# A change to a kernel

A Trainium2 kernel in raw Bass. Each change is traced through the code before it is run; then its result is given, and at the end why.

## The inputs

From the reference program:

~~~python
D_MODEL = 1024
BATCH = 1
SEQ = 256
DEPTH = 2
PLE_DIM = 256
DIFF_HEADS = 8
DIFF_HEAD_DIM = 64
DIFF_V_DIM = 2 * DIFF_HEAD_DIM
MLA_HEADS = 8
MLA_Q_RANK = 384
MLA_KV_RANK = 256
MLA_NOPE_DIM = 64
MLA_ROPE_DIM = 32
MLA_V_DIM = 64
ROPE_THETA = 10000.0
REL_BUCKETS = 32
REL_MAX_DIST = 128
DENSE_FF = 2816
N_EXPERTS = 8
TOP_K = 2
EXPERT_FF = 3584
EXPERT_BLOCK = 128
Q_BLOCK = 128
EPS = 1e-5
DEEPNORM_ALPHA = (2.0 * DEPTH) ** 0.25
DEEPNORM_BETA = (8.0 * DEPTH) ** -0.25
N_DENSE = (DEPTH + 1) // 2
N_MOE = DEPTH // 2
DIFF_Q_COLS = DIFF_HEADS * 2 * DIFF_HEAD_DIM
DIFF_K_COLS = DIFF_HEADS * 2 * DIFF_HEAD_DIM
DIFF_V_COLS = DIFF_HEADS * DIFF_V_DIM
GATE_COLS = 2 * D_MODEL
IN_SIZES = (DIFF_Q_COLS, DIFF_K_COLS, DIFF_V_COLS, MLA_Q_RANK, MLA_KV_RANK, MLA_ROPE_DIM, GATE_COLS)
IN_SPLIT_IDX = [sum(IN_SIZES[:j + 1]) for j in range(len(IN_SIZES) - 1)]
IN_COLS = sum(IN_SIZES)
GRID_W = 64
EPS_2 = 1e-6
A_HEADS = 8
A_KV_HEADS = 2
A_HEAD_DIM = 64
A_BLOCK = 128
def setup_inputs(seed=0):
    out = dict(first_inputs(seed))
    for name, value in second_inputs(seed + 1).items():
        if name != "x":
            out[name + "_2"] = value
    return out
def setup_inputs(seed=0):
    import zlib
    import numpy as np
    out = dict(_drawn_inputs(seed))
    spreads = {}
    factors = {'b_gate': 4.847,
     'diff_subln_g': 3.43,
     'mla_q_norm_g': 4.995,
     'mla_kv_norm_g': 7.088,
     'q_norm_g_2': 8.0,
     'k_norm_g_2': 8.0}
    for name, (base, spread) in spreads.items():
        noise = np.random.default_rng([zlib.crc32(name.encode()), seed]).standard_normal(out[name].shape)
        drawn = base * np.exp(spread * noise) if base else spread * noise
        out[name] = jnp.asarray(drawn.astype(out[name].dtype))
    for name, factor in factors.items():
        out[name] = (out[name] * factor).astype(out[name].dtype)
    return out
~~~

## The kernel

This version passes the check below. Parts that the changes do not touch are left out, as marked.

~~~python
import math
from contextlib import ExitStack
from dataclasses import dataclass
import concourse.bass as bass
from concourse import mybir
from concourse.alu_op_type import AluOpType as ALU
F32 = mybir.dt.float32
F32R = mybir.dt.float32r
I32 = mybir.dt.int32
I16 = mybir.dt.int16
ACT = mybir.ActivationFunctionType
AX = mybir.AxisListType
# ... lines 13 to 18 left out
ALL = slice(None)
# ... lines 20 to 41 left out
    def up(self, name, *keys, by=1):
        if name not in self.sems:
            self.sems[name] = self.new(name)
        self.n[name] = self.n.get(name, 0) + by
        for key in keys:
            self.found[key] = (self.sems[name], self.n[name])
        return self.sems[name], by
    def at(self, *key):
        if self.known is None:
            return None, 0
        return self.known[key]
    def counted(self):
        self.known, self.found, self.n = self.found, {}, {}
class Memory:
    def __init__(self, nc, ctx):
        self.nc, self.serial = nc, 0
        t = lambda name, shape, dt=F32, c=ctx, side=None: self.new(name, shape, dt, c, side)
        hl = lambda name, shape, c, side=None: (self.new(name + "h", shape, F32R, c, side),
                                                self.new(name + "l", shape, F32R, c, side))
        self.ps = [ctx.enter_context(nc.psum_tensor(f"ps{i}", [128, 1024], F32)) for i in range(4)]
# ... lines 62 to 65 left out
        self.xT = hl("xT", [128, 8, 256], ctx, "right")
        self.ident = t("ident", [128, 128])
# ... lines 68 to 140 left out
    def moe(self, t, hl, c):
        self.y1 = t("y", [128, 2, 1024], F32, c)
        with ExitStack() as c0:
            self.gate, self.mask = t("gate", [128, 2, 8], F32, c0), t("mask", [128, 2, 8], F32, c0)
# ... lines 145 to 151 stand in the diff
                self.pf1, self.pTe1, self.gE1, self.gP1 = self.ple(t, hl, c1)
                self.lgt, self.rv = t("lgt", [128, 2, 8], F32, c1), t("rv", [128, 8], F32, c1)
# ... lines 154 to 159 stand in the diff
            self.gm, self.odn = t("gm", [128, 4, 2, 512], F32, c0), t("odn", [128, 2, 8, 64], F32, c0)
            with ExitStack() as c1:
# ... lines 162 to 197 left out
        self.S = [t(f"S{k}", [128, 2, 4, 64], F32, c) for k in range(2)]
        self.u, self.dwT, self.qdT = two("u", [128, 512]), two("wT", [128, 4, 128]), two("qdT", [128, 4, 128])
        self.R, self.W, self.Q = two("R", [128, 8, 128]), two("W", [128, 2, 512]), two("Q", [128, 512])
# ... lines 201 to 206 left out
    def __init__(self, stage, x, W, form, kt, n0, w, needs=()):
        self.stage, self.x, self.form, self.kt, self.n0, self.w, self.needs = stage, x, form, kt, n0, w, needs
# ... lines 209 to 213 left out
class Plan:
    def __init__(self, a, m, lead=True):
        self.a, self.m, self.slot, self.gemms, self.order = a, m, {}, {}, []
# ... lines 217 to 239 left out
    def mixer(self, i):
        a, m = self.a, self.m
        W = a["w_in"][i]
# ... lines 243 to 247 left out
        for cb in range(2):
# ... lines 249 to 286 left out
        for cb in (2, 3, 0, 1):
            job += self.gemm(("g", i, cb), "gate", m.xT, W, "a", 8, 3744 + 512 * cb, 512, xt)
        for cb in range(2):
# ... lines 290 to 306 left out
        for cb in range(2):
# ... lines 308 to 311 left out
        for cb in range(2):
# ... lines 313 to 316 left out
    def ffn(self, i):
# ... lines 318 to 320 left out
        for cb in range(2):
# ... lines 322 to 326 left out
        if i == 0:
            o += pg[0] + pg[1]
            for cb in range(6):
                for nm, W in (("w1", a["dense_w1"][0]), ("w3", a["dense_w3"][0])):
                    o += self.gemm((nm, cb), "ffn", m.xT, W, "b", 8, 512 * cb, min(512, 2816 - 512 * cb), xt)
            for cb in range(2):
                o += self.gemm(("w2", cb), "ffn", m.hT, a["dense_w2"][0], "a", 22, 512 * cb, 512,
                               [("hT", c) for c in range(6)])
# ... lines 335 to 366 stand in the diff
        o += [("rms", f"n{l}")]
        xt = [("xT", f"n{l}", 1)]
# ... lines 369 to 393 left out
        for cb in range(2):
            o += self.gemm(("od", l, cb), "merge2", m.obT3, a["w_o_dn_2"][l], "a", 4, 512 * cb, 512, [("odT", l)])
        o += [("mdT", l, 0), ("mdT", l, 1)]
        for cb in range(2):
# ... lines 398 to 434 left out
        for cb in range(6):
# ... lines 436 to 444 left out
class Engine:
    def __init__(self, k, e):
        self.e, self.p, self.m, self.a, self.c = e, k.plan, k.m, k.a, k.counts
        self.at = k.counts.at
        self.prev, self.next_unit, self.tiles = None, 0, 2
    def up(self, name, *keys):
        sem, by = self.c.up(name, *keys)
        self.prev = (sem, self.c.n[name])
        return sem, by
# ... lines 454 to 458 left out
    def psum(self, *key):
        return self.m.ps[self.p.slot[key]]
    def run(self):
        order, j = self.p.order, 0
# ... lines 463 to 500 left out
        self.prev, self.next_unit = state
class Tensor(Engine):
# ... lines 503 to 511 left out
    def fill(self, key, *free):
        s = min((s for s in range(4) if s not in self.open), key=lambda s: self.used[s])
        self.touch(s)
        for f in self.free[s]:
            self.e.wait_ge(*self.at(*f))
        self.free[s] = free
        self.p.slot[key] = s
        return self.m.ps[s]
# ... lines 520 to 526 left out
    def do(self, step):
        what, a = step[0], step[1:]
# ... lines 529 to 580 left out
        elif what == "pT":
            self.e.wait_ge(*self.at("ld", "pf", a[0]))
            self.turned("ple", self.m.pf if a[0] == 0 else self.m.pf1, ("pT",) + a, 0, 2)
        elif what == "count":
# ... lines 585 to 592 stand in the diff
            self.scatter(*a)
        elif what == "ctr":
# ... lines 595 to 607 left out
        elif what in ("dd", "de", "kq", "gram", "qkT", "t0", "lq", "lu", "du", "s1", "s2"):
# ... lines 609 to 628 left out
        ps, (xh, xl) = self.psum(*g), G.x
# ... lines 630 to 646 left out
    def unit(self, g, j):
# ... lines 648 to 653 left out
        (xh, xl), kt, last = G.x, G.kt, j == len(G.units) - 1
# ... lines 655 to 658 left out
        ps = self.psum(*g)
# ... lines 660 to 693 left out
        else:
            tiles = reversed(range(self.tiles)) if G.form == "m" else range(2)
            if early:
# ... lines 697 to 706 left out
                tiles = ()
# ... lines 708 to 733 left out
        ps = self.fill(key, key)
# ... lines 735 to 742 left out
            self.tile("ln", self.m.hrm, tag, t, ("rms", tag, t, 0), ("rms", tag, t, 1))
        elif tag != "f1":
            self.tile("ln", self.m.x, tag, t, *([("ld", "x", t)] * 2 if tag == "x0" else [("ln", tag, t, c) for c in range(2)]))
    def tile(self, stage, src, tag, t, *ready):
        ps = self.fill(("xT", tag, t), ("xT", tag, t))
        self.awake(ps, {("n0", 0): 12, ("f20", 1): 3, ("f21", 1): 3}.get((tag, t), 0))
        for c in range(2):
            self.e.wait_ge(*self.at(*ready[c]))
            for k in range(4 * c, 4 * c + 4):
                ins = self.e.transpose(ps[:, k * 128:k * 128 + 128], src[:, t, k * 128:k * 128 + 128], self.m.ident[:, :])
            ins.then_inc(*self.up("turned_" + stage, ("full", "xT", tag, t, c)))
# ... lines 754 to 758 left out
        ps = self.fill(key, key)
# ... lines 760 to 765 left out
        e, m, key = self.e, self.m, ("far", i)
        ps = self.fill(key, ("bias", i))
# ... lines 768 to 780 left out
        e, m, ps = self.e, self.m, self.psum("far", i)
# ... lines 782 to 800 left out
        ps = self.fill(("ms", i, hp), ("ms", i, hp))
# ... lines 802 to 810 left out
        ps = self.fill(key, key)
# ... lines 812 to 818 left out
        ps = self.fill(("mp", i, hp), ("ob", i, hp))
# ... lines 820 to 832 left out
        ps = self.fill(("ds", i, h), ("ds", i, h))
# ... lines 834 to 841 left out
        ps = self.fill(("dv", i, h), ("oa", i, h))
# ... lines 843 to 849 left out
        ps = self.psum("dv", i, h)
# ... lines 851 to 856 left out
        ins = e.matmul(ps[:, 512:640], m.wT[:, b, 256:384], v(0), start=True, stop=True)
        ins.then_inc(*self.up("mm_diff", ("full", "dv", i, h)))
        self.close("dv", i, h)
    def counts(self):
# ... lines 861 to 867 stand in the diff
    def open_expert(self, g):
        G, u = self.p.gemms[g], self.p.unit[g, 0]
        ps, (xh, xl), w = self.fill(g, ("ev",) + g), G.x, G.w
# ... lines 871 to 878 left out
    def count_tokens(self):
        e, m = self.e, self.m
        ps = self.fill(("pos",), ("cnt",))
        e.wait_ge(*self.at("mask"))
        e.wait_ge(*self.at("ld", "tri"))
        e.matmul(ps[:, 0:8], m.tri[:, 0, :], m.mask[:, 0, :], start=True, stop=True)
        e.matmul(ps[:, 8:16], m.tri[:, 1, :], m.mask[:, 0, :], start=True, stop=False)
        e.matmul(ps[:, 8:16], m.tri[:, 0, :], m.mask[:, 1, :], start=False, stop=True)
# ... lines 887 to 905 stand in the diff
        for s in range(2):
            for q in range(2):
                o = s * 256 + q * 128
                ins = e.transpose(ps[:, o:o + 128], m.selg[:, q, s * 128:s * 128 + 128], m.ident[:, :])
        ins.then_inc(*self.up("turned_moe", ("full", "turn", ex)))
    def across(self, ex, cb):
        e, m = self.e, self.m
        ps = self.fill(("ac", ex, cb), ("hTe", ex, cb))
# ... lines 914 to 919 left out
    def scatter(self, ex, cb):
        e, m = self.e, self.m
        ps = self.fill(("sc", ex, cb), ("y", ex, cb))
        e.wait_ge(*self.at("selgT", ex))
        e.wait_ge(*self.at("ev", "e2", ex, cb))
# ... lines 925 to 931 left out
        key = ("ctr", l, j)
        ps = self.fill(key, key)
# ... lines 934 to 941 left out
        ps = self.fill(("gTq", l), ("gTq", l))
# ... lines 943 to 948 left out
        ps = self.fill(("gTk", l), ("gTk", l))
# ... lines 950 to 958 left out
        ps = self.fill(("gs", l, hp), ("gexp", l, hp))
# ... lines 960 to 967 left out
        ps = self.fill(("gp", l, hp), ("ob2", l, hp))
# ... lines 969 to 978 left out
        if what in ("dd", "de", "kq", "gram", "qkT"):
# ... lines 980 to 984 left out
    def delta_front(self, what, l, t=0, d=0):
        e, m = self.e, self.m
        key = (what, l, t, d) if what in ("de", "qkT") else (what, l, t) if what != "dd" else (what, l)
# ... lines 988 to 1044 left out
        key = (what,) + a
# ... lines 1046 to 1076 left out
        ps = self.fill(("u", l, step), ("u", l, step, 1))
# ... lines 1078 to 1094 left out
    def delta_scan(self, what, l, step, n):
        e, m, N = self.e, self.m, (l, step, n)
        first, S = step == 0 and n == 0, m.S[n % 2]
        rows = [slice(64 * (n ^ d), 64 * (n ^ d) + 64) for d in range(2)]
        half = lambda h: slice(64 * (h % 2), 64 * (h % 2) + 64)
# ... lines 1100 to 1129 left out
        ps = self.fill(("s2",) + N, ("S",) + N)
# ... lines 1131 to 1148 left out
def half(k):
# ... lines 1150 to 1152 left out
def bands(ps, n=2):
    return ps[:, :].rearrange("p (t n) -> p t n", t=n)
# ... lines 1155 to 1164 left out
class Scalar(Engine):
# ... lines 1166 to 1173 left out
    def high(self, stage, key, src, dst):
        self.e.wait_ge(*self.at("full", *key))
        self.e.activation(dst, src, ACT.Copy).then_inc(*self.up("hi_" + stage, ("hiT",) + key))
# ... lines 1177 to 1183 left out
    def do(self, step):
        e, m, what, a = self.e, self.m, step[0], step[1:]
# ... lines 1186 to 1236 left out
        elif what == "gates":
            c = slice(2 * a[1], 2 * a[1] + 2)
            e.wait_ge(*self.at("ev", "g", a[0], 2 * a[1] + 1))
            e.activation(m.g[:, c], m.g[:, c], ACT.Sigmoid).then_inc(*self.up("a_gate", ("gate",) + a))
# ... lines 1241 to 1248 left out
        elif what == "pT":
            dst = m.pTe if a[0] == 0 else m.pTe1
# ... lines 1251 to 1270 stand in the diff
                .then_inc(*self.up("a_moe", ("selgT", a[0])))
        elif what == "across":
# ... lines 1273 to 1275 left out
            e.activation(m.hTe[0][:, 4 * cb:4 * cb + 4, 0:n], bands(self.psum("ac", ex, cb), 4)[:, :, 0:n], ACT.Copy) \
                .then_inc(*self.up("a_moe", ("hiT", "hTe", ex, cb)))
# ... lines 1278 to 1285 left out
        elif what == "sig":
# ... lines 1287 to 1289 left out
            e.activation(m.sgd, m.cv[a[1]][:, :, :], ACT.Sigmoid).then_inc(*self.up("a_conv", ("tsg",) + a))
        elif what == "ctr":
            e.wait_ge(*self.at("full", "ctr", *a))
            e.activation(m.qkv[:, a[1]], bands(self.psum("ctr", *a)), ACT.Copy).then_inc(*self.up("a_conv", ("ctr",) + a))
# ... lines 1294 to 1311 left out
        elif what in ("dd", "de", "kq", "qkT", "t0", "lq", "du", "s2"):
# ... lines 1313 to 1330 left out
    def product(self, g, G):
# ... lines 1332 to 1340 left out
        ps = self.psum(*g)
# ... lines 1342 to 1344 left out
        if nm in ("q", "k"):
            dst = m.qT if nm == "q" else m.kT
# ... lines 1347 to 1350 left out
        elif nm in ("cq", "ck"):
            dst = m.cq if nm == "cq" else m.ck
# ... lines 1353 to 1363 left out
        elif nm == "w1":
            if g[1]:
                e.wait_ge(*self.at("ev", "w3", g[1] - 1))
            e.activation(m.sgm[:, 0:2 * G.w], ps[:, 0:2 * G.w], ACT.Sigmoid).then_inc(*self.up("a_ffn", ("sgm", g[1])))
        elif nm == "pp":
            gP = m.gP if g[1] == 0 else m.gP1
            e.activation(gP[:, :, g[2], :], bands(ps), ACT.Copy).then_inc(*self.up("a_ple", ("ev",) + g))
        elif nm == "pg":
            if g[2]:
                e.wait_ge(*self.at("py", g[1], 0))
            e.activation(m.gE[:, :, :], bands(ps), ACT.Sigmoid).then_inc(*self.up("a_ple", ("ev",) + g))
        elif nm == "pr":
            c, o = g[1], 8 if g[1] == 0 else 0
            if c == 0:
                e.activation(m.lgt[:, :, :], bands(ps)[:, :, 0:8], ACT.Copy).then_inc(*self.up("a_route", ("logits",)))
            else:
                e.wait_ge(*self.at("py", 1, c - 1))
            e.activation(m.gE1[:, :, o:THIRD], bands(ps)[:, :, o:THIRD], ACT.Sigmoid).then_inc(*self.up("a_ple", ("ev",) + g))
        elif nm == "e1":
            ex, cb = g[1:]
# ... lines 1384 to 1395 stand in the diff
            e.activation(m.cin[g[2] % 2][:, :, 2:258], bands(ps, 4), ACT.Copy).then_inc(*self.up("a_conv", ("ev",) + g))
        elif nm == "zb":
            zr, k = m.odn[:, :, :, :].rearrange("p t h n -> p t (h n)"), g[2]
            if k == 0:
                e.activation(m.bd[:, :, :], bands(ps)[:, :, 0:32], ACT.Copy).then_inc(*self.up("a_beta", ("bdv", g[1])))
# ... lines 1401 to 1404 left out
        elif nm == "gm":
            e.activation(m.gm[:, (g[2] + 2) % 4], bands(ps), ACT.Sigmoid).then_inc(*self.up("a_gate2", ("ev",) + g))
# ... lines 1407 to 1409 left out
        elif nm == "ka":
            pv = ps[:, :].rearrange("p (t h n) -> p t h n", t=2, n=64)
            e.activation(m.qk[:, :, 8:10, :], pv[:, :, 0:2, :], ACT.Copy)
            e.activation(m.va[:, :, :, :], pv[:, :, 2:4, :], ACT.Copy).then_inc(*self.up("a_grid", ("ev",) + g))
# ... lines 1414 to 1457 left out
    def heads(self, stage, key, dst, h0, hc, dk):
        self.e.wait_ge(*self.at("full", *key))
        self.e.activation(dst[:, h0:h0 + hc, :],
                          self.psum(*key)[0:dk, 0:hc * 256].rearrange("p (h n) -> p h n", h=hc), ACT.Copy) \
            .then_inc(*self.up("a_" + stage, key))
    def soft(self, stage, s, mx, sm, b, parts, ready, key, src=None):
        src = s[:, b] if src is None else src
# ... lines 1465 to 1470 left out
        ins.then_inc(*self.up("a_" + stage, key))
    def layernorm(self, tag):
# ... lines 1473 to 1477 left out
        self.root(("ln", tag, 1))
        if tag in JOINT.values():
# ... lines 1480 to 1490 stand in the diff
        if tag == "n0":
            for t in range(2):
# ... lines 1493 to 1507 left out
    def squares(self, t):
        for c in range(2):
            self.e.wait_ge(*self.at("ln", "f1", t, c))
# ... lines 1511 to 1560 left out
    def copy(self, full, key, dst, o, n, parts=0):
        src = self.psum(*full)[:, o:o + n]
# ... lines 1563 to 1565 left out
class Vector(Engine):
# ... lines 1567 to 1573 left out
    def low(self, stage, key, src, dst, sl, *keys):
        self.e.wait_ge(*self.at("hiT", *key))
        self.e.tensor_tensor(dst[1][sl], src, dst[0][sl].bitcast(F32), ALU.subtract) \
            .then_inc(*self.up("lo_" + stage, key, *keys))
    def rsqrt(self, key, dst, src, scale, eps, post=1.0):
# ... lines 1579 to 1586 left out
    def do(self, step):
        e, m, what, a = self.e, self.m, step[0], step[1:]
# ... lines 1589 to 1649 left out
        elif what == "pT":
            self.low("ple", ("pT",) + a, bands(self.psum("pT", *a), 4)[:, 0:2, :], m.pTe if a[0] == 0 else m.pTe1,
# ... lines 1652 to 1659 stand in the diff
        elif what == "route":
            self.route()
        elif what == "count":
# ... lines 1663 to 1680 stand in the diff
            self.low("moe", ("hTe", ex, cb), bands(self.psum("ac", ex, cb), 4)[:, :, 0:n], m.hTe,
                     (ALL, slice(4 * cb, 4 * cb + 4), slice(0, n)))
        elif what == "scatter" and a != (7, 1):
            yy = m.y1[:, :, 512 * a[1]:512 * a[1] + 512]
            e.wait_ge(*self.prev)
            e.wait_ge(*self.at("full", "sc", *a))
            e.tensor_tensor(yy, yy, bands(self.psum("sc", *a)), ALU.add).then_inc(*self.up("d_moe", ("y",) + a))
# ... lines 1688 to 1740 left out
        elif what in ("dd", "de", "gram", "M0", "lu", "dr", "du"):
            self.delta(what, *a)
        elif what in ("s1", "s2"):
# ... lines 1744 to 1795 left out
    def put_bias(self, i):
        e, m, ps = self.e, self.m, self.psum("far", i)
        e.wait_ge(*self.at("full", "bias", i))
        if i < 8:
            k = slice(16 * i, 16 * i + 16)
            dst = m.bias[:, :, :].rearrange("p h (a n) -> p h a n", a=3)[:, :, 0:3:2, k]
            src = bands(ps)[:, :, 0:256].rearrange("p a (n x h) -> p x h a n", x=2, h=8)
            mask = m.cmask[:, :].rearrange("p (a n) -> p a n", a=3)[:, 0:3:2, k].unsqueeze(1).broadcast_to([128, 8, 2, 16])
        else:
            k = slice(128 + 32 * (i - 8), 160 + 32 * (i - 8))
            dst = m.bias[:, :, k]
# ... lines 1807 to 1825 left out
        c1, c2 = 6.28125, 0.0019350051879882812
        c3 = 2 * math.pi - c1 - c2
        src = m.ang
# ... lines 1829 to 1848 left out
        for nm, dst, n, g, gn, o in (("cq", m.cq, 384, m.gq, "gq", 0), ("ck", m.ck, 256, m.gk, "gk", 2)):
# ... lines 1850 to 1887 left out
    def heads_out(self, stage, full, sm, ob, key):
# ... lines 1889 to 1892 left out
        for q in range(2):
            po = bands(self.psum(*full))[:, :, (1 - q) * 64:(1 - q) * 64 + 64]
            oo = ob[:, 1 - q, 128 * hp:128 * hp + 128].rearrange("p (m n) -> p m n", m=2)
            rb = sm[:, b, q::2].unsqueeze(2).broadcast_to([128, 2, 64])
# ... lines 1897 to 1953 left out
    def layernorm(self, tag):
# ... lines 1955 to 1961 left out
        for t in range(2):
# ... lines 1963 to 1968 left out
                e.tensor_tensor(yy, yy, bands(self.psum("sc", 7, 1))[:, t, :], ALU.add).then_inc(*self.up("d_moe", ("y", 7, 1)))
# ... lines 1970 to 1984 left out
            e.wait_ge(*self.at("sqrt", "ln", tag, t))
            e.reciprocal(r, r).then_inc(*self.up("d_ln"))
            e.wait_ge(*self.prev)
            for c in range(2):
                k = slice(512 * c, 512 * c + 512)
                e.scalar_tensor_tensor(x[:, t, k], y[:, t, k], r, b[:, k], ALU.mult, ALU.add) \
                    .then_inc(*self.up("d_ln", ("ln", tag, t), ("ln", tag, t, c)))
# ... lines 1992 to 1997 left out
    def add_tile(self, g, t):
        e, m = self.e, self.m
        xx, ps = (m.y0 if g[0] == "w2" else m.x)[:, t, 512:1024], bands(self.psum(*g))[:, t, :]
        e.wait_ge(*self.at("full", *g, t))
        keys = [("ev",) + g + (t,)] + ([("ev",) + g] if t else [])
        if g[0] == "wo":
# ... lines 2004 to 2014 stand in the diff
        if g in JOINT:
            return
        if nm in ("q", "k", "v", "cq", "ck", "uq", "ukv", "pp", "pr", "e2", "dc", "gm", "qa", "ka"):
            return
        ps = self.psum(*g)
# ... lines 2020 to 2029 left out
        if nm == "g":
            for t in range(2):
                e.wait_ge(*self.at("ld", "g", *g[1:], t))
# ... lines 2033 to 2037 left out
        elif nm in ("bd", "od"):
            dst, gate = (m.m, m.g) if nm == "bd" else (m.md, m.gm)
# ... lines 2040 to 2055 left out
        elif nm in ("wo2", "dn"):
# ... lines 2057 to 2082 left out
            e.tensor_tensor(hh, bands(ps)[:, 0:self.tiles, :], hh, ALU.mult).then_inc(*self.up("d_moe", ("ev",) + g))
# ... lines 2084 to 2087 left out
            e.tensor_tensor(hh, bands(ps)[:, 0:self.tiles, :], hh, ALU.mult).then_inc(*self.up("d_moe", ("ev",) + g))
# ... lines 2089 to 2108 left out
    def rank(self):
        e, m = self.e, self.m
        e.wait_ge(*self.at("logits"))
        e.wait_ge(*self.at("ld", "rv"))
        rb = m.rv[:, :].unsqueeze(1).broadcast_to([128, 2, 8])
        wide = lambda x_: x_.unsqueeze(2).broadcast_to([128, 2, 8])
        for s in range(2):
            e.tensor_reduce(m.mm[:, s, :], m.lgt[:, :, :], AX.X, ALU.max).then_inc(*self.up("d_route"))
            e.wait_ge(*self.prev)
            e.tensor_tensor(m.ky[:, :, :], m.lgt[:, :, :], wide(m.mm[:, s, :]), ALU.is_equal).then_inc(*self.up("d_route"))
            e.wait_ge(*self.prev)
            e.tensor_tensor(m.ky[:, :, :], m.ky[:, :, :], rb, ALU.mult).then_inc(*self.up("d_route"))
            e.wait_ge(*self.prev)
            e.tensor_reduce(m.kx[:, :], m.ky[:, :, :], AX.X, ALU.max).then_inc(*self.up("d_route"))
            e.wait_ge(*self.prev)
            e.tensor_tensor(m.oh[:, s, :, :], rb, wide(m.kx[:, :]), ALU.is_equal).then_inc(*self.up("d_route"))
            e.wait_ge(*self.prev)
            if s == 0:
                e.scalar_tensor_tensor(m.lgt[:, :, :], m.oh[:, 0, :, :], -3.0e38, m.lgt[:, :, :], ALU.mult, ALU.add) \
                    .then_inc(*self.up("d_route"))
# ... lines 2129 to 2146 stand in the diff
        e.wait_ge(*self.prev)
        e.tensor_tensor(m.gate[:, :, :], m.oh[:, 0, :, :], m.oh[:, 1, :, :], ALU.add).then_inc(*self.up("d_route", ("routed",)))
    def count_tokens(self):
        e, m = self.e, self.m
        e.wait_ge(*self.at("full", "pos"))
        ps = self.psum("pos")
        e.tensor_copy(m.cnt[:, :], ps[0:1, 16:24])
        e.tensor_copy(m.pos[:, :, :], ps[:, 0:16].rearrange("p (t n) -> p t n", t=2)).then_inc(*self.up("d_route", ("cnt",)))
# ... lines 2155 to 2176 stand in the diff
    def rms(self, tag):
        e, m = self.e, self.m
# ... lines 2179 to 2190 left out
    def rms_tile(self, tag, t):
# ... lines 2192 to 2196 left out
        e.reciprocal(r, r).then_inc(*self.up("d_root"))
# ... lines 2198 to 2204 left out
    def head_norm(self, sem, key, x3, n, g, sq, o, scale, post, done, first=()):
# ... lines 2206 to 2351 left out
        before = (l, step, 0) if n else (l, 0, 1)
# ... lines 2353 to 2369 left out
        ps = self.psum("s2", *N)
# ... lines 2371 to 2419 left out
class Pool(Engine):
# ... lines 2421 to 2423 left out
    def load(self, key, dst, src):
        n = len(self.landed)
        if n >= NLOAD:
            self.e.wait_ge(*self.landed[n - NLOAD])
        name = f"load{n % NLOAD}"
        self.e.dma_start(dst, src).then_inc(*self.c.up(name, ("ld",) + key, by=16))
        self.landed.append((self.c.sems[name], self.c.n[name]))
    def rows(self, key, dst, src, n):
# ... lines 2432 to 2443 left out
    def do(self, step):
        e, m, w, what, a = self.e, self.m, self.a, step[0], step[1:]
# ... lines 2446 to 2467 left out
        elif what == "mT" and a[1] == 1:
            i = a[0]
            e.wait_ge(*self.at("full", "mT", i, 1))
            self.load(("pf", i), (m.pf if i == 0 else m.pf1)[:, :, :], w["p"][i].rearrange("a (t p) d -> p (a t) d", p=128))
            if i == 0:
                self.rows(("fg", 0), m.fg[:, :], w["ln_ffn_g"][0:1, :], 1024)
                self.rows(("fb", 0), m.fb[:, :], w["ln_ffn_b"][0:1, :], 1024)
            else:
# ... lines 2476 to 2487 stand in the diff
            e.wait_ge(*self.at("full", "e2", 7, 1))
            self.rows(("gn", "n0"), m.gn[:, :], w["norm_mix_g_2"][0:1, :], 1024)
# ... lines 2490 to 2496 left out
        elif what == "cstart":
            l = a[0]
            e.wait_ge(*self.at("xT", f"n{l}", 1))
# ... lines 2500 to 2523 left out
        elif what == "zn":
# ... lines 2525 to 2527 left out
            e.wait_ge(*self.at("ld", "ng", l))
# ... lines 2529 to 2537 left out
        elif what == "kd":
# ... lines 2539 to 2542 left out
            e.tensor_tensor(heads(m.kd[d][:, :]), heads(m.qkv[:, 1, t, :]),
                            m.dsm[:, 2, t, 8 * d:8 * d + 8].unsqueeze(2).broadcast_to([128, 8, 64]), ALU.mult) \
                .then_inc(*self.up("p_delta", ("kd",) + a))
        elif what == "fstart":
# ... lines 2547 to 2552 stand in the diff
        self.rows(("gk", i), m.gk[:, :], w["mla_kv_norm_g"][i:i + 1, :], 256)
    def delta_decayed(self, l, t, d):
# ... lines 2555 to 2576 left out
class Sync(Engine):
# ... lines 2578 to 2580 left out
    def run(self):
# ... lines 2582 to 2586 left out
        for u, (_, _, kc, _, w) in enumerate(p.units):
# ... lines 2588 to 2591 left out
            e.dma_start(m.raw[u % NRAW][:, 0:kc * w], src).then_inc(*self.c.up(f"raw{u % NRAW}", ("raw", u), by=16))
        e.wait_ge(*self.at("ev", "dn", 1, 0))
        for t in range(2):
            e.wait_ge(*self.at("ev", "dn", 1, 1, t))
            e.dma_start(self.out[0, t * 128:t * 128 + 128, :], m.x[:, t, :]).then_inc(*self.c.up("result", ("result",), by=16))
# ... lines 2597 to 2604 left out
def program(nc, a, out):
    with ExitStack() as ctx:
        m = Memory(nc, ctx)
# ... lines 2608 to 2613 stand in the diff
        k.counts.counted()
        block = ctx.enter_context(nc.Block())
        @block.sync
# ... lines 2617 to 2631 left out
def laid_out(units):
    import numpy as np
    rows = [W[k0 * 128:(k0 + kc) * 128, n0:n0 + w].reshape(kc, 128, w).transpose(1, 0, 2).reshape(-1)
# ... lines 2635 to 2643 left out
def constants():
# ... lines 2645 to 2651 left out
    pos = np.arange(256)
    row, col = (pos // 64).astype(f), (pos % 64).astype(f)
# ... lines 2654 to 2657 left out
    for low in (True, False):
# ... lines 2659 to 2667 left out
    step = np.tile(np.eye(32) - np.eye(32, k=1), (1, 4)).astype(f)
    own = np.zeros((128, 5), f)
    own[:, 0:4] = np.arange(128)[:, None] // 32 == np.arange(4)[None, :]
# ... lines 2671 to 2676 stand in the diff
    import numpy as np
    arrays, a = {}, {}
    again = {"positions_q": np.asarray(inputs["positions"]).reshape(2, 128).T,
# ... lines 2680 to 2700 left out
~~~

## The check

Each version is built for the chip and then run in the instruction-level simulator with its race detector on. The run must end, and the outputs must be finite and agree with the reference within bounds. A version can fail by a data race, a semaphore race, a deadlock, NaN or inf, wrong values, a read of memory that it has not written, or a refusal by the build. The simulator fills memory that was never written with NaN and refuses most reads of bytes that still belong to an earlier tile. The race detector takes semaphore waits and drains, with what follows from them, as order. Queue order serves between TensorE's matmuls and transposes, except in the row-tile case below; on another engine it does not order a compute instruction's write after an earlier compute instruction's read, whatever the distance. It also counts as data races, when nothing orders them, two engines on one PSUM bank and 32-partition quadrant, reads included; two matmuls from different row tiles of one tiling mode into one bank and quadrant; and two Pool instructions in which different Q7 cores both read or both write the same 16 partitions, the cores being counted from each operand's start partition. A wait on an engine's compute instruction covers its earlier compute instructions. Most reads of SBUF or PSUM bytes last written under another tensor's name are refused, padding included.

## Change 1, to the kernel above

~~~diff
--- before.py
+++ after.py
@@ -145,7 +145,10 @@
             self.pos, self.cnt = t("pos", [128, 2, 8], F32, c0), t("cnt", [1, 8], I32, c0)
             with ExitStack() as c1:
                 self.fg1, self.fb1 = t("fg", [128, 1024], F32, c1), t("fb", [128, 1024], F32, c1)
-            self.xs, self.iota = hl("xs", [128, 2, 1024], c0), t("iota", [128, 256], I16, c0)
+            self.xg, self.yg = t("xg", [128, 2, 1024], F32, c0), t("yg", [128, 2, 1024], F32, c0)
+            self.iota, self.idx = t("iota", [128, 256], I16, c0), t("idx", [128, 2], I32, c0)
+            self.row, self.gz = t("row", [128, 2, 2], I32, c0), t("gz", [128, 2, 2], F32, c0)
+            self.tokf, self.tok = t("tokf", [128, 2, 2], F32, c0), t("tok", [128, 2, 2], F32R, c0)
             self.sel, self.selg = t("sel", [128, 2, 256], F32R, c0), t("selg", [128, 2, 256], F32, c0)
             self.selgT = t("selgT", [128, 2, 256], F32, c0)
             with ExitStack() as c1:
@@ -154,6 +157,8 @@
                 self.ky, self.oh = t("ky", [128, 2, 8], F32, c1), t("oh", [128, 2, 2, 8], F32, c1)
                 self.mm, self.kx = t("mm", [128, 2, 2], F32, c1), t("kx", [128, 2], F32, c1)
                 self.g12, self.tri = t("g12", [128, 3, 2], F32, c1), t("tri", [128, 2, 128], F32, c1)
+                self.ri, self.rf = t("ri", [128, 4, 8], F32, c1), t("rf", [128, 3, 2], F32, c1)
+                self.off7 = t("off7", [128, 2, 2], F32, c1)
             self.hTe, self.hb = hl("hTe", [128, 28, 256], c0), t("hb", [128, 2, 2, 512], F32, c0)
     def second(self, t, hl, c):
         with ExitStack() as c0:
@@ -335,32 +340,39 @@
         else:
             W = a["w_route_gate"]
             pr = [self.gemm(("pr", c), "route", m.xT, W, "a", 8, THIRD * c, THIRD, xt) for c in range(3)]
-            o += [("rows",)] + pr[0] + [("rank",)] + pr[1][0:1] + [("count",)] + pr[1][1:2] + [("route",)] + pr[2][0:1]
-            o += [("counts",)] + pr[2][1:2] + [("gather", 0)]
+            o += [("rows",)] + pr[0] + [("rank",)] + pr[1][0:1] + [("count",), ("select", 0)] + pr[1][1:2]
+            o += [("index", 0), ("places",), ("route",)] + pr[2][0:1] + [("counts",)] + pr[2][1:2] + [("lift", 0)]
             self.moe()
         o += [("ln", f"f{i}")]
     def moe(self):
         a, m, o = self.a, self.m, self.order
         for ex in range(8):
             W1, W3, W2 = a["expert_w1"][0, ex], a["expert_w3"][0, ex], a["expert_w2"][0, ex]
-            xg = [("xg", ex, half, d0) for half in range(2) for d0 in (0, 4)]
+            xg = [("xT", f"e{ex}", 0)]
             o += [("gains",)] if ex == 7 else []
-            o += [("begin", ex), ("turn", ex)]
+            o += [("begin", ex), ("upper", ex)] + ([("turn", ex)] if ex == 7 else [])
             for cb in range(7):
                 o += self.gemm(("e1", ex, cb), "moe", m.xT, W1, "m", 8, 512 * cb, 512, xg)
                 if cb > 0:
                     o += [("across", ex, cb - 1)]
                 o += self.gemm(("e3", ex, cb), "moe", m.xT, W3, "m", 8, 512 * cb, 512, xg)
-                if cb == 5 and ex < 7:
+                if cb == 1 and ex < 7:
                     o += [("select", ex + 1)]
+                if cb == 2 and ex < 7:
+                    o += [("index", ex + 1)]
+                if ex == 7 and cb in (1, 3):
+                    o += [("fetch", cb // 2)]
+                if ex == 7 and cb in (2, 4):
+                    o += [("combine", cb // 2 - 1)]
             if ex < 7:
-                o += [("gather", ex + 1), ("across", ex, 6)]
+                o += [("lift", ex + 1), ("across", ex, 6)]
             e2 = [self.gemm(("e2", ex, cb), "moe", m.hTe, W2, "m", 28, 512 * cb, 512, [("hTe", ex, c) for c in range(7)])
                   for cb in range(2)]
-            n = 3 if ex == 7 else 7
-            if ex == 7:
-                o += e2[0][0:1] + [("across", 7, 6)]
-            o += e2[0][ex == 7:] + e2[1][0:n] + [("scatter", ex, 0)] + e2[1][n:] + [("scatter", ex, 1), ("finish", ex)]
+            if ex < 7:
+                o += e2[0] + e2[1] + [("finish", ex)]
+            else:
+                o += e2[0][0:1] + [("across", 7, 6)] + e2[0][1:] + e2[1][0:3] + [("scatter", 7, 0)] + e2[1][3:]
+                o += [("scatter", 7, 1), ("finish", 7)]
     def mixer2(self, l):
         a, m, o = self.a, self.m, self.order
         W = a["w_in_2"][l]
@@ -585,8 +597,13 @@
             self.count_tokens()
         elif what == "counts":
             self.counts()
-        elif what == "gather":
-            self.gather(*a)
+        elif what == "index":
+            self.index(*a)
+        elif what == "lift":
+            ex = a[0]
+            self.tile("moe", self.m.xg, f"e{ex}", 0, ("xg", ex, 0), ("xg", ex, 0))
+        elif what == "upper":
+            self.upper(*a)
         elif what == "across":
             self.across(*a)
         elif what == "scatter":
@@ -861,7 +878,8 @@
         self.e.wait_ge(*self.at("cnt"))
         self.count = [self.e.value_load(self.m.cnt[0:1, ex:ex + 1], min_val=0, max_val=256) for ex in range(8)]
     def expert(self, ex, j0, j1):
-        self.turn(ex)
+        if ex == 7:
+            self.turn(ex)
         self.opened = ("e1", ex, 0)
         self.open_expert(self.opened)
         super().expert(ex, j0, j1)
@@ -887,19 +905,29 @@
         e.matmul(ps[0:1, 16:24], m.tri[:, 1, 0:1], m.mask[:, 0, :], start=True, stop=False)
         ins = e.matmul(ps[0:1, 16:24], m.tri[:, 1, 0:1], m.mask[:, 1, :], start=False, stop=True)
         ins.then_inc(*self.up("mm_route", ("full", "pos")))
-    def gather(self, ex):
-        e, m = self.e, self.m
+    def index(self, ex):
+        e, m, key = self.e, self.m, ("idx", ex)
+        ps = self.fill(key, key)
         e.wait_ge(*self.at("sel", ex))
-        for half in range(2):
-            for d0 in (0, 4):
-                key = ("xg", ex, half, d0)
-                ps = self.fill(key, key)
-                for d in range(4):
-                    for q in range(2):
-                        ins = e.matmul(ps[:, d * 256:d * 256 + 256],
-                                       m.xs[half][:, q, (d0 + d) * 128:(d0 + d + 1) * 128], m.sel[:, q, :],
-                                       start=(q == 0), stop=(q == 1))
-                ins.then_inc(*self.up("mm_moe", ("full",) + key))
+        if ex == 0:
+            e.wait_ge(*self.at("tok"))
+        for h in range(2):
+            for q in range(2):
+                ins = e.matmul(ps[:, 2 * h:2 * h + 2], m.sel[:, q, 128 * h:128 * h + 128], m.tok[:, q, :], start=(q == 0), stop=(q == 1))
+        ins.then_inc(*self.up("mm_route", ("full",) + key))
+    def upper(self, ex):
+        e, m, tag = self.e, self.m, f"u{ex}"
+        ps = self.fill(("xT", tag, 1), ("xT", tag, 1))
+        if self.tiles == 1:
+            for c in range(2):
+                e.nop().then_inc(*self.up("turned_upper", ("full", "xT", tag, 1, c)))
+            return
+        e.wait_ge(*self.at("xg", ex, 1))
+        for c in range(2):
+            for k in range(4 * c, 4 * c + 4):
+                ins = e.transpose(ps[:, k * 128:k * 128 + 128], m.xg[:, 1, k * 128:k * 128 + 128], m.ident[:, :])
+            ins.then_inc(*self.up("turned_upper", ("full", "xT", tag, 1, c)))
+        e.wait_ge(*self.at("xT", tag, 1))
     def turn(self, ex):
         e, m = self.e, self.m
         ps = self.fill(("turn", ex), ("selgT", ex))
@@ -1251,20 +1279,18 @@
             self.high("ple", ("pT",) + a, bands(self.psum("pT", *a), 4)[:, 0:2, :], dst[0][:, :, :])
         elif what == "route":
             e.wait_ge(*self.at("g12"))
-            e.activation(m.g12[:, 0, :], m.g12[:, 0, :], ACT.Exp).then_inc(*self.up("a_route", ("gexp",)))
-        elif what == "rows":
-            for t in range(2):
-                e.wait_ge(*self.at("ln", "m1", t))
-            e.activation(m.xs[0][:, :, :], m.x[:, :, :], ACT.Copy).then_inc(*self.up("a_route", ("xsh",)))
+            e.activation(m.g12[:, 1:3, :], m.g12[:, 1:3, :], ACT.Sigmoid).then_inc(*self.up("a_route", ("g12s",)))
         elif what == "counts":
             e.wait_ge(*self.at("cnt"))
             self.count = [e.value_load(m.cnt[0:1, ex:ex + 1], min_val=0, max_val=256) for ex in range(8)]
-        elif what == "gather":
-            for d0 in (0, 4):
-                key = ("xg", a[0], 0, d0)
-                e.wait_ge(*self.at("full", *key))
-                e.activation(m.xT[0][:, d0:d0 + 4, :], bands(self.psum(*key), 4), ACT.Copy) \
-                    .then_inc(*self.up("a_moe", key))
+        elif what == "lift":
+            self.tile_high(f"e{a[0]}", 0)
+        elif what == "upper":
+            if self.tiles == 2:
+                self.tile_high(f"u{a[0]}", 1, "upper")
+            else:
+                for c in range(2):
+                    e.nop().then_inc(*self.up("hi_upper", ("hiT", "xT", f"u{a[0]}", 1, c)))
         elif what == "turn":
             e.wait_ge(*self.at("full", "turn", a[0]))
             e.activation(m.selgT[:, :, :], bands(self.psum("turn", a[0]), 4)[:, 0:2, :], ACT.Copy) \
@@ -1384,12 +1410,16 @@
             if cb > 1:
                 e.wait_ge(*self.at("full", "ac", ex, cb - 2))
             elif ex:
-                e.wait_ge(*self.at("full", "sc", ex - 1, cb))
+                e.wait_ge(*self.at("stored", ex - 1, cb))
             e.activation(m.hb[:, cb % 2, 0:self.tiles, :], bands(ps)[:, 0:self.tiles, :], ACT.Sigmoid) \
                 .then_inc(*self.up("a_moe", ("hbs", ex, cb)))
         elif nm == "e2":
-            e.activation(m.hb[:, g[2], 0:self.tiles, :], bands(ps)[:, 0:self.tiles, :], ACT.Copy) \
-                .then_inc(*self.up("a_moe", ("ev",) + g))
+            ex, cb, n = g[1], g[2], self.tiles
+            e.activation(m.hb[:, cb, 0:n, :], bands(ps)[:, 0:n, :], ACT.Copy).then_inc(*self.up("a_moe", ("ev",) + g))
+            if ex < 7:
+                rows = self.a["yd"][256 * ex:256 * ex + 128 * n, 512 * cb:512 * cb + 512].rearrange("(s p) n -> p s n", p=128)
+                e.wait_ge(*self.prev)
+                e.dma_start(rows, m.hb[:, cb, 0:n, :]).then_inc(*self.c.up(f"stored{cb}", ("stored", ex, cb), by=16))
         elif nm == "dc":
             if g[2] == 2:
                 e.wait_ge(*self.at("tap", g[1], 0))
@@ -1480,11 +1510,11 @@
             self.more()
         if tag != "f1":
             self.tile_high(tag, 1)
-    def tile_high(self, tag, t):
+    def tile_high(self, tag, t, stage="ln"):
         ps = bands(self.psum("xT", tag, t), 8)
         for c in range(2):
             k = slice(4 * c, 4 * c + 4)
-            self.high("ln", ("xT", tag, t, c), ps[:, k, :], self.m.xT[0][:, k, t * 128:t * 128 + 128])
+            self.high(stage, ("xT", tag, t, c), ps[:, k, :], self.m.xT[0][:, k, t * 128:t * 128 + 128])
     def rms(self, tag):
         l = int(tag[-1])
         g = ("dn", l - 1) if tag[0] == "n" else ("wo2", l)
@@ -1652,8 +1682,6 @@
                      (ALL, ALL, ALL))
         elif what == "bog":
             self.branch_gate(("bo", a[0], 1))
-        elif what == "rows":
-            self.rows_low()
         elif what == "rank":
             self.rank()
             self.gated(0)
@@ -1663,18 +1691,32 @@
             self.count_tokens()
         elif what == "counts":
             self.gated(1)
-            self.select(0)
         elif what == "select":
             self.select(a[0])
-        elif what == "gather":
+        elif what == "index":
+            ex = a[0]
+            if ex:
+                for h in range(2):
+                    e.wait_ge(*self.at("xg", ex - 1, h))
+            e.wait_ge(*self.at("full", "idx", ex))
+            e.tensor_copy(m.idx[:, :], self.psum("idx", ex)[:, 0:4:2]).then_inc(*self.up("d_moe", ("idx", ex)))
+        elif what == "places":
+            self.places()
+        elif what == "lift":
             if a[0] == 0:
                 self.gated(2)
-            for d0 in (0, 4):
-                key = ("xg", a[0], 1, d0)
-                e.wait_ge(*self.at("full", *key))
-                e.tensor_copy(m.xT[1][:, d0:d0 + 4, :], bands(self.psum(*key), 4)).then_inc(*self.up("d_moe", key))
+            self.tile_low(f"e{a[0]}", 0)
             if a[0] == 0:
                 self.counts()
+        elif what == "upper":
+            if self.tiles == 2:
+                self.tile_low(f"u{a[0]}", 1, "upper")
+            else:
+                for c in range(2):
+                    tag = f"u{a[0]}"
+                    e.nop().then_inc(*self.up("lo_upper", ("xT", tag, 1, c), *([("xT", tag, 1)] if c else [])))
+        elif what == "combine":
+            self.combine(*a)
         elif what == "across":
             ex, cb = a
             n = 128 * self.tiles
@@ -2004,11 +2046,11 @@
             e.scalar_tensor_tensor(xx, xx, ALPHA, ps, ALU.mult, ALU.add).then_inc(*self.up("d_x", *keys))
         else:
             e.tensor_tensor(xx, xx, ps, ALU.add).then_inc(*self.up("d_x", *keys))
-    def tile_low(self, tag, t):
+    def tile_low(self, tag, t, stage="ln"):
         ps = bands(self.psum("xT", tag, t), 8)
         for c in range(2):
             k = slice(4 * c, 4 * c + 4)
-            self.low("ln", ("xT", tag, t, c), ps[:, k, :], self.m.xT, (ALL, k, slice(t * 128, t * 128 + 128)),
+            self.low(stage, ("xT", tag, t, c), ps[:, k, :], self.m.xT, (ALL, k, slice(t * 128, t * 128 + 128)),
                      *([("xT", tag, t)] if c else []))
     def product(self, g, G):
         e, m, nm = self.e, self.m, g[0]
@@ -2129,18 +2171,47 @@
                 e.wait_ge(*self.prev)
         e.tensor_tensor(m.mask[:, :, :], m.oh[:, 0, :, :], m.oh[:, 1, :, :], ALU.add) \
             .then_inc(*self.up("d_route", ("mask",)))
-        e.tensor_tensor(m.g12[:, 0, :], m.mm[:, 1, :], m.mm[:, 0, :], ALU.subtract) \
-            .then_inc(*self.up("d_route", ("g12",)))
+        for s in range(2):
+            ins = e.tensor_tensor(m.g12[:, 1 + s, :], m.mm[:, s, :], m.mm[:, 1 - s, :], ALU.subtract)
+        ins.then_inc(*self.up("d_route", ("g12",)))
+        e.wait_ge(*self.at("ld", "tok"))
+        e.tensor_copy(m.tok[:, :, :], m.tokf[:, :, :]).then_inc(*self.up("d_route", ("tok",)))
+    def places(self):
+        e, m = self.e, self.m
+        rb = m.rv[:, :].unsqueeze(1).broadcast_to([128, 2, 8])
+        ri, pair = m.ri[:, :, :].rearrange("p (s t) n -> p s t n", s=2), m.rf[:, 0:2, :]
+        last = m.oh[:, :, :, 7]
+        e.wait_ge(*self.prev)
+        e.scalar_tensor_tensor(m.ky[:, :, :], rb, -256.0, m.pos[:, :, :], ALU.mult, ALU.add).then_inc(*self.up("d_route"))
+        e.wait_ge(*self.prev)
+        for s in range(2):
+            ins = e.tensor_tensor(ri[:, s], m.oh[:, s, :, :], m.ky[:, :, :], ALU.mult)
+        ins.then_inc(*self.up("d_route"))
+        e.wait_ge(*self.prev)
+        e.reduce_sum(pair, ri, AX.X).then_inc(*self.up("d_route"))
+        e.wait_ge(*self.prev)
+        e.tensor_tensor(m.rf[:, 2, :], m.rf[:, 1, :], m.rf[:, 0, :], ALU.subtract)
+        e.tensor_scalar(m.off7[:, :, :], last, -1.0, 1.0, ALU.mult, ALU.add).then_inc(*self.up("d_route"))
+        e.wait_ge(*self.prev)
+        e.tensor_tensor(m.ri[:, 0, 0:2], last[:, 0, :], m.rf[:, 2, :], ALU.mult)
+        e.tensor_tensor(m.ri[:, 0, 2:4], last[:, 1, :], m.rf[:, 2, :], ALU.mult).then_inc(*self.up("d_route"))
+        e.wait_ge(*self.prev)
+        e.tensor_tensor(m.rf[:, 0, :], m.rf[:, 0, :], m.ri[:, 0, 0:2], ALU.add)
+        e.tensor_tensor(m.rf[:, 1, :], m.rf[:, 1, :], m.ri[:, 0, 2:4], ALU.subtract).then_inc(*self.up("d_route"))
+        e.wait_ge(*self.prev)
+        e.tensor_scalar(m.row[:, :, :], pair, 2048.0, None, ALU.add).then_inc(*self.up("d_route", ("row",)))
+    def combine(self, t):
+        e, m, y = self.e, self.m, self.m.y1[:, t, :]
+        for s in range(2):
+            e.wait_ge(*self.at("yg", t, s))
+            e.wait_ge(*self.prev)
+            e.scalar_tensor_tensor(y, m.yg[:, s, :], m.gz[:, s, t:t + 1], y, ALU.mult, ALU.add) \
+                .then_inc(*self.up("d_moe", ("combined", t)))
     def route(self):
         e, m = self.e, self.m
         wide = lambda x_: x_.unsqueeze(2).broadcast_to([128, 2, 8])
-        e.wait_ge(*self.at("gexp"))
-        e.tensor_scalar(m.g12[:, 1, :], m.g12[:, 0, :], 1.0, None, ALU.add).then_inc(*self.up("d_route"))
-        e.wait_ge(*self.prev)
-        e.reciprocal(m.g12[:, 1, :], m.g12[:, 1, :]).then_inc(*self.up("d_route"))
-        e.wait_ge(*self.prev)
-        e.tensor_tensor(m.g12[:, 2, :], m.g12[:, 0, :], m.g12[:, 1, :], ALU.mult).then_inc(*self.up("d_route"))
-        e.wait_ge(*self.prev)
+        e.wait_ge(*self.at("g12s"))
+        e.tensor_tensor(m.gz[:, :, :], m.g12[:, 1:3, :], m.off7[:, :, :], ALU.mult)
         for s in range(2):
             ins = e.tensor_tensor(m.oh[:, s, :, :], m.oh[:, s, :, :], wide(m.g12[:, 1 + s, :]), ALU.mult)
         ins.then_inc(*self.up("d_route"))
@@ -2155,22 +2226,17 @@
     def counts(self):
         self.e.wait_ge(*self.at("cnt"))
         self.count = [self.e.value_load(self.m.cnt[0:1, ex:ex + 1], min_val=0, max_val=256) for ex in range(8)]
-    def rows_low(self):
-        e, m = self.e, self.m
-        e.wait_ge(*self.at("xsh"))
-        e.tensor_tensor(m.xs[1][:, :, :], m.x[:, :, :], m.xs[0][:, :, :].bitcast(F32), ALU.subtract) \
-            .then_inc(*self.up("d_route"))
     def select(self, ex):
         e, m = self.e, self.m
         if ex == 0:
             e.wait_ge(*self.prev)
             e.wait_ge(*self.at("ld", "iota"))
         else:
-            e.wait_ge(*self.at("full", "turn", ex - 1))
-            e.wait_ge(*self.at("full", "xg", ex - 1, 1, 4))
+            e.wait_ge(*self.at("full", "idx", ex - 1))
         for t in range(2):
-            e.tensor_scalar(m.selg[:, t, :], m.iota[:, :], m.pos[:, t, ex:ex + 1], m.gate[:, t, ex:ex + 1], ALU.is_equal,
-                            ALU.mult)
+            if ex == 7:
+                e.tensor_scalar(m.selg[:, t, :], m.iota[:, :], m.pos[:, t, ex:ex + 1], m.gate[:, t, ex:ex + 1], ALU.is_equal,
+                                ALU.mult)
             ins = e.tensor_scalar(m.sel[:, t, :], m.iota[:, :], m.pos[:, t, ex:ex + 1], m.mask[:, t, ex:ex + 1],
                                   ALU.is_equal, ALU.mult)
         ins.then_inc(*self.up("d_moe", ("sel", ex)))
@@ -2476,12 +2542,38 @@
                 self.rows(("rv",), m.rv[:, :], w["c_rev"], 8)
                 self.load(("tri",), m.tri[:, :, :], w["c_tri"])
                 self.rows(("iota",), m.iota[:, :], w["c_iota"], 256)
+                self.load(("tok",), m.tokf[:, :, :], w["c_tok"])
         elif what == "ln" and a[0] == "f0":
             e.wait_ge(*self.at("ln", "f0", 1))
             self.latent_rows(1)
+        elif what == "rows":
+            for t in range(2):
+                e.wait_ge(*self.at("ln", "m1", t))
+                self.load(("xd", t), w["xd"][128 * t:128 * t + 128, :], m.x[:, t, :])
+        elif what == "index":
+            ex = a[0]
+            e.wait_ge(*self.at("idx", ex))
+            if ex == 0:
+                for t in range(2):
+                    e.wait_ge(*self.at("ld", "xd", t))
+            else:
+                e.wait_ge(*self.at("full", "xT", f"e{ex - 1}", 0, 1))
+                e.wait_ge(*self.at("full", "xT", f"u{ex - 1}", 1, 1))
+            for h in range(2):
+                self.taken(f"xg{h}", ("xg", ex, h), m.xg[:, h, :], w["xd"], m.idx[:, h:h + 1])
+        elif what == "fetch":
+            t = a[0]
+            if t:
+                e.wait_ge(*self.at("combined", 0))
+            else:
+                e.wait_ge(*self.at("row"))
+                for cb in range(2):
+                    e.wait_ge(*self.at("stored", 6, cb))
+            for s in range(2):
+                self.taken(f"yg{s}", ("yg", t, s), m.yg[:, s, :], w["yd"], m.row[:, s, t:t + 1])
         elif what == "gains":
-            for half in range(2):
-                e.wait_ge(*self.at("xg", 7, half, 4))
+            e.wait_ge(*self.at("full", "xT", "e7", 0, 1))
+            e.wait_ge(*self.at("full", "xT", "u7", 1, 1))
             self.rows(("fg", 1), m.fg1[:, :], w["ln_ffn_g"][1:2, :], 1024)
             self.rows(("fb", 1), m.fb1[:, :], w["ln_ffn_b"][1:2, :], 1024)
         elif what == "rms" and a[0] == "n0":
@@ -2547,6 +2639,9 @@
             l = a[0]
             e.wait_ge(*self.at("xT", f"f2{l}", 1))
             self.load(("cwf", l), m.cwf[:, :, :], w["ffn_conv_w_2"][l])
+    def taken(self, name, key, dst, src, index):
+        self.e.indirect_dma_start(dst, None, src, bass.IndirectOffsetOnAxis(ap=index, axis=0)) \
+            .then_inc(*self.c.up(name, key, by=16))
     def latent_rows(self, i):
         m, w = self.m, self.a
         self.rows(("gq", i), m.gq[:, :], w["mla_q_norm_g"][i:i + 1, :], 384)
@@ -2608,6 +2703,8 @@
         plan = Plan(a, m)
         size = sum(128 * kc * w for _, _, kc, _, w in plan.units)
         a["units"] = nc.dram_tensor("in_units_dram", (size,), F32, kind="ExternalInput").ap()
+        a["xd"] = nc.dram_tensor("rows_x", (256, 1024), F32, kind="Internal").ap()
+        a["yd"] = nc.dram_tensor("rows_y", (2048, 1024), F32, kind="Internal").ap()
         k = Kernel(plan, m, a, out, Counts(lambda n: ctx.enter_context(nc.semaphore(n))))
         for engine in (Tensor, Scalar, Vector, Pool, Sync):
             engine(k, Dry()).run()
@@ -2671,6 +2768,7 @@
     own[:, 4] = np.tile([-2] + thresholds()[1:], 4)
     return {"c_step": step, "c_own": own, "c_ident": np.eye(128, dtype=f), "c_invf": invf[None], "c_cmask": cm,
             "c_rev": np.arange(8, 0, -1).astype(f)[None], "c_grid": np.ascontiguousarray(grid),
+            "c_tok": np.stack([np.stack([np.arange(128) + 128 * t] * 2, 1) for t in range(2)], 1).astype(f),
             "c_tri": np.ascontiguousarray(tri), "c_iota": np.arange(256, dtype=np.int16)[None],
             "c_dn": np.ascontiguousarray(dn)}
 def prepare(nc, inputs):
~~~

### Trace

1. Hunks in order.
- Memory: `xs` out; `xg`, `yg`, `idx`, `row`, `gz`, `tokf`, `tok`, `ri`, `rf`, `off7` in.
- Order: `select`, `index`, `places`, `lift`, `upper`, `fetch`, `combine` placed; `turn` and `scatter` kept for expert 7 only.
- Tensor: `gather` becomes `index` (PSUM columns 0:4), `tile("moe", ...)` and `upper`, with nops when `self.tiles == 1`.
- Scalar: sigmoid of `g12`, `tile_high`, `hb` stored to DRAM `yd` on `stored{cb}`.
- Vector: `idx` copy, `places`, `combine`, `route` through `gz`, `select` with `selg` only for 7.
- Pool: `xd` store, indirect gathers on `xg{h}` and `yg{s}`, new waits in `gains`.
- Program and constants: DRAM `rows_x`, `rows_y`, `c_tok`.

2. Space. `xs` was two tensors of 8 KiB; `xg` and `yg` are two of 8 KiB. The rest adds a few hundred bytes per partition. Growth is small and the total cannot be formed.

3. Row numbers. `rb` is 8..1, so `rb * -256 + pos` for expert e is 256e - 2048 + pos, and the final `+ 2048.0` gives 256e + pos. Expert 0, pos 5: 5. Expert 6, pos 40: 1576. Expert 7 would give 1792 and up, which no store writes. Is an unwritten row fetched? With `last[:, 0]` = 1, `rf[0] + (rf[1] - rf[0])` is the other choice's row; with `last[:, 1]` = 1, `rf[1] - (rf[1] - rf[0])` is `rf[0]`. `off7` zeroes that gain in `gz`. Closed.

4. Are the remaining rows written? The store covers `256 * ex : 256 * ex + 128 * n`. If n is 1 the expert has at most 128 tokens, so pos < 128. Closed by that line, taking the branch to be on the count (its lines are left out).

5. `index`. Each half sums `sel * tok` over q = 0, 1 into columns 2h:2h+2. The second half's start flag clears bits only after the first half's group is complete, so no partial sum is lost. Values reach 255 and are small integers. Empty slots give index 0, a legal row of `xd`. `idx` reads columns 0 and 2. `sel` is rewritten only after `wait_ge(*self.at("full", "idx", ex - 1))`.

6. Gates. Sigmoid of mm0 - mm1 and mm1 - mm0 gives the two softmax weights. `places` reads `m.oh` before `route` multiplies it, with waits on `self.prev` between. `turn(7)` reads `selg`; its former wait stood in `gather`. Now `index(7)`, in expert 6 at cb 2, waits `sel` 7 earlier on Tensor, and `select(7)` writes `selg` before its increment. Closed.

7. Stores. `wait_ge(*self.prev)` precedes the DMA from `hb`. Reuse of `hb` in expert ex waits `stored` ex-1 of that cb: 16, 32, ... 112. Only that many increments have been issued, so the full value means all landed. Fetch 0 waits 112 on both semaphores, covering experts 0 to 6. Closed.

8. `xT` rewriting. `lift` writes columns 0:128 after the full signal of transposes queued behind the last e3 matmuls. `upper` does the same for 128:256, then Tensor waits `("xT", tag, 1)`. The opening of e1 waits `("xT", "e..", 0)` through needs; which tiles it touches is in lines left out. Transposes 0..3 and 4..7 fall in different banks, so Scalar's c = 0 read does not share a bank with Tensor's c = 1 writes.

9. Nops in `upper`. The Trainium skill's PSUM page says that an increment on a nop may fire while earlier engine instructions are still in flight. For counting this is harmless: in a two-tile expert Tensor waits for Vector's result before leaving `upper`, so older `turned_upper` increments have arrived. The remaining question is what a one-tile expert fails to wait for: it returns before `e.wait_ge(*self.at("xg", ex, 1))`, though Pool always gathers both halves.

10. Expert 0, one tile. `xg(0, 1)` is in flight and Tensor never waits for it. The next write of `xg[:, 1]` is `index(1)` on Pool. Vector first runs `for h in range(2): e.wait_ge(*self.at("xg", ex - 1, h))`, then writes `idx`; Pool waits `("idx", 1)`. The first gather has landed. Middle trip, `index(4)`: Vector waits `xg(3, 0)` and `xg(3, 1)` at 64 each. Closed. The Tensor reads of half 0 are covered by `("full", "xT", "e3", 0, 1)`.

11. Last trip. `index(7)` in expert 6 issues `xg(7, 0)` and `xg(7, 1)`, bringing each semaphore to 128. There is no `index(8)`. Who waits for 128 on `xg1`? Only Tensor's `upper(7)` in the two-tile branch. The next Pool step is `gains`: it waits `("full", "xT", "e7", 0, 1)`, which implies `xg(7, 0)` landed, and `("full", "xT", "u7", 1, 1)`, which in the one-tile branch is the second nop. That nop follows no wait on `xg(7, 1)`.

12. Does `gains` write those bytes? `fg1` and `fb1`, 4 KiB each, are allocated in inner stack `c1`, which closes; `xg`, 8 KiB, is allocated next from the same place. So `fg1` lies on `xg[:, 0]` and `fb1` on `xg[:, 1]`. The loads of `fg` and `fb` rows therefore overwrite `xg`; the reader waits at the head of `gains` exist for that reuse.

13. Could something else order the gather before the `fb` load? `load` waits only on entries in `self.landed`, and `taken` appends nothing there. The interior of `rows` is left out, but its landing list does not hold the gather either. Both are Pool DMAs, but the Trainium skill's DMA page says two DMAs through the same engine or queue are not ordered; the completion semaphore is the order. The wait on `idx(7)` covers the index being ready, not the gather landing. Two writes of the same bytes are thus unordered.

14. Is the one-tile branch taken for expert 7? 256 tokens with two choices over 8 experts average 64 per expert. A count above 128 for expert 7 is unlikely, though router data is not given.

15. Remaining places. `yg` is refilled after `("combined", 0)`, whose key is last set at s = 1. `combine` waits `self.prev` for each s, so the in-place sum is ordered. For expert 7 Scalar does `upper` before `turn`, while Tensor issues `turn` first; the slots differ, so no cycle appears. How Pool walks steps inside an expert is in lines left out.

16. Weighing. Row arithmetic, stores and per-expert gathers close. The unclosed place is the final gather of half 1 against the `fb1` load in a one-tile expert 7. The gather would have long landed in time, so values would be right, but nothing orders the two writes. The forecast is a data race.

Verdict before the run: it fails with a data race (chance of passing: 14 in 100).

### Result

The version failed with a data race.

~~~text
RaceCondition: Single-core race (core 0)
WRITE(fb_106) without proper synchronization with prior op WRITE(xg_107) that updates xg1 to 128, but this WRITE only waited on xg1 >= 112. Both are SDMA packets (numbered per (queue, engine) ring, over the whole run, in the order their producers registered them): prior is packets on SWDGE queue 0 (qPoolDynamic) engines 0,1,2,3,4,5,6,7,8,9,10,11,12,13,14,15 (#66 on engine 0); current is packets on SWDGE queue 0 (qPoolDynamic) engines 0,1,2,3,4,5,6,7,8,9,10,11,12,13,14,15 (#68 on engine 0): same ring (engine 0), but no packet from #66 up to (not including) #68 carries DMB or WB, and a bit on th [cut]
Prior Instruction I-1412 :  PL DMACopy out=[dt.float32@xg_107_set+1024:[[2048, 128], [1, 1024]]] in=[dt.float32@rows_x_set:[[1024, 256], [1, 1024]], dt.int32@idx_110_set+1:[[2, 128], [1, 1]], R[Pool_last_index_1410]] queue=qPoolDynamic mode=Copy oob_is_err=True cce_op=AluOpType.bypass single_packet=False ant_dge_precooked=False  update:S[xg1]+=16
Current Instruction I-1418 :  PL DMACopy wait:S[load4]>=96 out=[dt.float32@fb_106_set:[[1024, 128], [1, 1024]]] in=[dt.float32@in_ln_ffn_b_dram_set+1024:[[0, 128], [1, 1024]]] queue=qPoolDynamic mode=Copy oob_is_err=True cce_op=AluOpType.bypass single_packet=False ant_dge_precooked=False  update:S[load4]+=16
~~~

## Trying a fix

Step 11 found this: `I-1412`, the gather of half 1 by `index(7)`, takes `xg1` to 128, while `fb_106` (`I-1418`) waited only for 112. A repair must make `gains` on Pool wait for `("xg", 7, 1)`, whichever branch `upper` takes.

~~~diff
--- before.py
+++ after.py
@@ -2575,4 +2575,5 @@
             e.wait_ge(*self.at("full", "xT", "e7", 0, 1))
             e.wait_ge(*self.at("full", "xT", "u7", 1, 1))
+            e.wait_ge(*self.at("xg", 7, 1))
             self.rows(("fg", 1), m.fg1[:, :], w["ln_ffn_g"][1:2, :], 1024)
             self.rows(("fb", 1), m.fb1[:, :], w["ln_ffn_b"][1:2, :], 1024)
~~~

The added wait asks `xg1` for 128, which Pool's own earlier gather supplies, so it orders the `fb` load in both branches and can close no cycle. Half 0 is already covered through the `e7` transposes, and `yg` through `combine`. No space or increment is added. The risk is a later fault that the stop hid: expert 7's combine and scatter, the bytes reused after it, or the final values. Chance of passing: 80 in 100.

The patched version passed the check.

The patched version passed, so the wait for 128 on `xg1` closes the race, and the later faults that the forecast feared did not show; it was not run on a chip. The patch cures the fault. In a one-tile expert 7 it holds the two loads, and Pool's steps behind them, until the last gather of half 1 has landed; in a two-tile expert 7 the wait adds no order.

## Why change 1 failed

The rule is in the Trainium skill's DMA page: a later DMA on one queue is not ordered behind an earlier one's write, and only the full completion count says that the data landed.

Before the change these bytes held `xs`, which Scalar and Vector wrote, so no DMA write could be pending there; the old waits in `gains` on the copies out of PSUM covered the last reads. On a chip a gather landing late would overwrite the norm bias, so the hazard is real; how often it strikes is not run.

The trace in hindsight. The forecast was right. Steps 11 to 13 decided it, and they hold.

The result settles step 14's open doubt: the wait that the message reports shows that expert 7 ran with one tile. It also confirms step 12's overlap for `fb1` with half 1; the pair `fg1` and half 0 is not in the message, and the patched version passed with that pair ordered through the `e7` transposes, as step 11 had it.

Step 4 (the count branch), step 8 (what the opening of e1 touches), step 13 (the interior of `rows`) and step 15 (Pool's walk through an expert) leaned on left-out lines. The patched version's pass agrees with steps 3 and 4 that no unwritten row is fetched in this run. Step 16's "would have long landed in time" is a guess, not run.

To carry over. When a branch replaces real work with a nop that still signals, check whether a DMA issued on both branches loses its only completion wait, above all the last transfer before its buffer's bytes are reused under another name.
